# A change to a kernel

A Trainium2 kernel in raw Bass. Each change is traced through the code before it is run; then its result is given, and at the end why.

## The inputs

From the reference program:

~~~python
D_MODEL = 1024
BATCH = 1
SEQ = 1024
DEPTH = 1
GRID_W = 64
CTX_LEN = 256
MIX_DIM = D_MODEL
ATT_DIM = MIX_DIM // 2
CONV_DIM = MIX_DIM - ATT_DIM
HEAD_DIM = 64
N_HEADS = ATT_DIM // HEAD_DIM
NA_ROWS = 8
NA_COLS = 16
CONV_WIDTH = 31
D_FF = 4 * D_MODEL
IN_PROJ_DIM = 3 * ATT_DIM + 2 * CONV_DIM
N_MOD = 6
ROPE_BASE = 10000.0
EPS = 1e-6
MEM_LEN = 256
N_HEADS_MLA = 8
QK_NOPE_DIM = 64
QK_ROPE_DIM = 32
QK_HEAD_DIM = QK_NOPE_DIM + QK_ROPE_DIM
V_HEAD_DIM = 64
Q_LORA_RANK = 3 * D_MODEL // 8
KV_LORA_RANK = D_MODEL // 4
MLA_WIDTH = N_HEADS_MLA * V_HEAD_DIM
CONV_WIDTH_2 = D_MODEL // 2
CONV_K = 3
N_HEADS_MEM = 4
MEM_HEAD_DIM = 128
MEM_WIDTH = N_HEADS_MEM * MEM_HEAD_DIM
N_BRANCH = 3
Q_BLOCK = 128
IN_SIZES = (Q_LORA_RANK, KV_LORA_RANK, QK_ROPE_DIM,
            CONV_WIDTH_2, CONV_WIDTH_2, CONV_WIDTH_2,
            MEM_WIDTH,
            MLA_WIDTH, CONV_WIDTH_2, MEM_WIDTH,
            N_BRANCH * D_MODEL)
IN_WIDTH = sum(IN_SIZES)
def setup_inputs(seed=0):
    out = dict(first_inputs(seed))
    for name, value in second_inputs(seed + 1).items():
        if name != "x":
            out[name + "_2"] = value
    return out
def setup_inputs(seed=0):
    import zlib
    import numpy as np
    out = dict(_drawn_inputs(seed))
    spreads = {}
    factors = {'ctx': 2.682,
     'norm1_g': 8.0,
     'norm2_g': 5.147,
     'dw_bias': 8.0,
     'conv_ln_g': 8.0,
     'conv_ln_b': 8.0,
     'rpb': 6.693,
     'b_gate_2': 4.6,
     'q_norm_g_2': 8.0,
     'kv_norm_g_2': 7.921,
     'q_head_g_2': 8.0,
     'k_head_g_2': 8.0,
     'mem_norm_g_2': 8.0,
     'mem_q_g_2': 8.0,
     'mem_k_g_2': 8.0,
     'conv_b_2': 6.959}
    for name, (base, spread) in spreads.items():
        noise = np.random.default_rng([zlib.crc32(name.encode()), seed]).standard_normal(out[name].shape)
        drawn = base * np.exp(spread * noise) if base else spread * noise
        out[name] = __import__('jax').numpy.asarray(drawn.astype(out[name].dtype))
    for name, factor in factors.items():
        out[name] = (out[name] * factor).astype(out[name].dtype)
    return out
~~~

## The kernel

This version passes the check below. Parts that the changes do not touch are left out, as marked.

~~~python
from contextlib import ExitStack
import numpy as np
import concourse.bass as bass
from concourse import mybir
F32 = mybir.dt.float32
F32R = mybir.dt.float32r
I32 = mybir.dt.int32
ALU = mybir.AluOpType
ACT = mybir.ActivationFunctionType
AX = mybir.AxisListType.X
P = 128
T = 1024
TT = T // P
HALF = 512
D = 1024
KD = D // P
CTX = 256
EPS = 1e-6
W_GRID = 64
ROWS = T // W_GRID
HEADS = 8
HD = 64
NA_R, NA_C = 8, 16
TAPS = 31
# ... lines 25 to 30 left out
QK = 96
NOPE = 64
ROPE = 32
NQL, NKVL = 3, 2
MH = 4
EARLY_TAPS = 15
TABLE = 2 * W_GRID - 1
# ... lines 38 to 40 left out
for _name, _n in [("c", 16), ("b_ada", 48), ("norm1", 8), ("norm2", 8), ("final", 8), ("norm_2", 8),
                  ("memn", 8), ("ln_g", 4), ("ln_b", 4), ("dwb", 4), ("dww", 4 * TAPS), ("b_gate", 24),
                  ("qn", 3), ("kvn", 2), ("qh", 1), ("kh", 1), ("cw", 12), ("cb", 4), ("mq", 1), ("mk", 1),
                  ("invf", 1), ("sign", 1), ("khr", 1)]:
# ... lines 45 to 50 stand in the diff
N_UNITS = sum(n for _, n in STAGE_UNITS)
UNIT0 = {}
_at = 0
for _name, _n in STAGE_UNITS:
    UNIT0[_name] = _at
    _at += _n
ATTN_SPLIT = UNIT0["out1"] + 2
# ... lines 58 to 71 stand in the diff
        at = (nc.sbuf_base + 63) // 64 * 64
        return at, at + 43 * 1024 + 512
    base, arena = sbuf_map()
    def fixed(name, shape, offset, dt=F32):
        return nc.alloc_sbuf_tensor_at(name, [P, *shape], dt, offset=base + offset)
    def place(name, shape, kib, dt=F32):
        return nc.alloc_sbuf_tensor_at(name, [P, *shape], dt, offset=arena + int(kib * 1024))
    KIB = 1024
    w_raw = fixed("w_raw", [2, 1024], 0)
    w_hi = fixed("w_hi", [2, 1024], 8 * KIB, F32R)
    w_lo = fixed("w_lo", [2, 1024], 16 * KIB, F32R)
    tmp = fixed("tmp", [4, T], 24 * KIB)
# ... lines 84 to 91 stand in the diff
    a1, a1c, a2 = der[:, 64:72], der[:, 72:80], der[:, 80:88]
    silu_c = der[:, 88:104]
    qh_s, mq_s = der[:, 104:105], der[:, 105:106]
    one_col = der[:, 106:107]
    eps_col = der[:, 107:108]
# ... lines 97 to 100 left out
    ctx_sb = place("ctx_sb", [KD, CTX], 36)
    hc_hi = place("hc_hi", [KD, CTX], 44, F32R)
    hc_lo = place("hc_lo", [KD, CTX], 52, F32R)
# ... lines 104 to 126 left out
    x1 = place("x1", [KD, T], 128)
    h2_hi = place("h2_hi", [KD, T], 96, F32R)
    h2_lo = place("h2_lo", [KD, T], 32, F32R)
    ff_hi = place("ff_hi", [KD, T], 0, F32R)
    ff_lo = place("ff_lo", [KD, T], 64, F32R)
    q_h = place("q_h", [HEADS, T], 0)
    k_h = place("k_h", [HEADS, T], 64)
# ... lines 134 to 140 stand in the diff
    kv_lat = place("kv_lat", [NKVL, T], 128)
    k_pe = place("k_pe", [T], 136)
    cos2 = place("cos2", [T], 140)
    kvl_hi = place("kvl_hi", [NKVL, T], 144, F32R)
    kvl_lo = place("kvl_lo", [NKVL, T], 152, F32R)
# ... lines 146 to 153 left out
    hm_hi = place("hm_hi", [KD, CTX], 141, F32R)
    hm_lo = place("hm_lo", [KD, CTX], 149, F32R)
    m_k = place("m_k", [MH, CTX], 157)
    m_v = place("m_v", [2, HALF], 133)
    q_mem = place("q_mem", [MH, T], 0)
# ... lines 159 to 162 left out
    rs1_again = place("rs1_again", [T], 160)
    prob = nc.alloc_sbuf_tensor_at("prob", [P, 2, T], F32, offset=base + 24 * KIB)
    prob_t = nc.alloc_sbuf_tensor_at("prob_t", [P, 2, TT, P], F32, offset=base + 32 * KIB)
# ... lines 166 to 171 stand in the diff
        if tag in SHARED:
            name = f"{SHARED[tag][0]}_{what}"
        if name not in sems:
            sems[name] = nc.alloc_semaphore(name)
        return sems[name]
    def reach(e, name, value):
        tag, _, what = name.partition("_")
        if tag in SHARED:
            kind, before = SHARED[tag]
            value = value + sum(COUNTS.get(f"{t}_{what}", n) for t, n in before)
        e.wait_ge(sem(name), value)
    raw_loaded = [sem("raw_loaded_0"), sem("raw_loaded_1")]
    free = [sem("region_free_0"), sem("region_free_1")]
    unit_split, unit_done = sem("unit_split"), sem("unit_done")
    class Pos:
        def __init__(self):
            self.use = 0
            self.count = {}
# ... lines 190 to 192 left out
        def add(self, name, n=1):
# ... lines 194 to 198 left out
    def copy(e, dst, src, **kw):
        return e.activation(dst, src, ACT.Copy, **kw)
    def mm3(pe, dst, wh, wl, xh, xl, first, last):
        pe.matmul(dst, wh, xh, start=first, stop=False)
        pe.matmul(dst, wh, xl, start=False, stop=False)
        return pe.matmul(dst, wl, xh, start=False, stop=last)
    def project(pe, use, unit, xh, xl, nk, width=T, m=P, off=0, step=P, wait_k=None):
        r, s = use % 2, unit % 2
        pe.wait_ge(unit_split, unit + 1)
        wait_region(pe, use)
        for lo in range(0, width, HALF):
            n = min(HALF, width - lo)
            for k in range(nk):
                if wait_k is not None and lo == 0:
                    wait_k(k)
                w = slice(off + k * step, off + k * step + m)
                last = mm3(pe, region[0:m, r, lo:lo + n], w_hi[:, s, w], w_lo[:, s, w],
                           xh[:, k, lo:lo + n], xl[:, k, lo:lo + n], k == 0, k == nk - 1)
        return last
# ... lines 218 to 240 left out
    def project_tokens(pe, use, units, xh, xl, nk, tiles, cols, rhs):
        r = use % 2
        wait_region(pe, use)
        for i, t in enumerate(tiles):
            for k in range(nk):
                xs = slice(t * P, t * P + P)
                dst = region[:, r, i * cols:(i + 1) * cols]
                pe.matmul(dst, xh[:, k, xs], rhs(w_hi, k), start=(k == 0), stop=False)
# ... lines 249 to 254 stand in the diff
            for lo in range(0, width, HALF):
                n = min(HALF, width - lo)
# ... lines 257 to 259 left out
    class Chain:
        def __init__(self, e, name):
            self.e, self.s, self.n = e, sem(name), 0
# ... lines 263 to 266 left out
    def meet(e, pos, engines=2, wait=True):
        n = pos.add(f"meet{engines}")
        e.drain().then_inc(sem(f"stage_end_{engines}"), 1)
        if wait:
            reach(e, f"stage_end_{engines}", engines * n)
    def rms_act(e, ch, tag, src, nk, width, n, scale_from_ready=None, tmp=tmp, rs=3):
        for k in range(nk):
# ... lines 274 to 277 left out
            e.activation(tmp[:, k % 2, 0:width], src(k), ACT.Square).then_inc(sem(f"{tag}_sq"), 1)
        reach(e, f"{tag}_sqmm", nk)
        root_act(e, tag, tmp[:, rs, 0:width], aux[:, 0:width], n, eps_col)
    def root_act(e, tag, dst, src, n, eps):
        e.activation(dst, src, ACT.Sqrt, scale=1.0 / n, bias=eps).then_inc(sem(f"{tag}_root"), 1)
    def inverse_dve(e, tag, k, root):
        reach(e, f"{tag}_root", k)
        e.reciprocal(root, root).then_inc(sem(f"{tag}_rs"), 1)
        reach(e, f"{tag}_rs", k)
    def rms_pe(e, tag, nk, width, tmp=tmp):
        column_sums(e, tag, lambda k: tmp[:, k % 2], nk, width)
    def rms_dve(e, ch, tag, width, tmp=tmp, rs=3):
        inverse_dve(e, tag, 1, tmp[:, rs, 0:width])
    def norm_act(e, ch, tag, nk, width, hi, scale, bias, func=ACT.Identity, tmp=tmp):
        for k in range(nk):
            t = tmp[:, k % 2, 0:width]
            reach(e, f"{tag}_nm", k + 1)
# ... lines 295 to 301 stand in the diff
                            ALU.subtract).then_inc(sem(f"{tag}_lo"), 1)
# ... lines 303 to 309 stand in the diff
        reach(e, f"{tag}_lo", nk)
    def split_act(e, tag, k, dst, src):
        copy(e, dst, src).then_inc(sem(f"{tag}_hi"), 1)
# ... lines 313 to 346 left out
        for _ in range(N_ADA):
            pos.next_use()
        reach(e, "ada_tr", N_ADA)
        both = pv[:, 0, 0:32].rearrange("p (m two) -> p m two", two=2)
        ch(e.tensor_tensor(mod_x[:, 0:16], both[:, :, 0], sp_("b_ada", 16), ALU.add))
        ch(e.tensor_tensor(mod_c, both[:, :, 1], sp_("b_ada", 16), ALU.add))
        ch(e.scalar_tensor_tensor(out=a1, in0=mod_x[:, 8:16], scalar=1.0, in1=sp_("norm1", 8), op0=ALU.add, op1=ALU.mult))
        ch(e.scalar_tensor_tensor(out=a1c, in0=mod_c[:, 8:16], scalar=1.0, in1=sp_("norm1", 8), op0=ALU.add, op1=ALU.mult))
# ... lines 355 to 388 left out
        ch(e.scalar_tensor_tensor(out=a2, in0=mod_x[:, 32:40], scalar=1.0, in1=sp_("norm2", 8), op0=ALU.add, op1=ALU.mult))
# ... lines 390 to 443 left out
        def rotate(dst, src, done=None):
# ... lines 445 to 464 left out
        for _ in range(6):
# ... lines 466 to 482 left out
        def __init__(self, tag, heads, nkeys, bufs, score, v_of, store, bias=None, extra=None, beside_pe=None, beside_dve=None):
            self.beside_pe, self.beside_dve = beside_pe, beside_dve
            self.tag, self.n, self.nkeys, self.nkt = tag, heads * TT, nkeys, nkeys // P
            self.score, self.v_of, self.store, self.bias, self.extra = score, v_of, store, bias, extra
            self.split = min(self.nkt, 4)
            self.prob, self.prob_t = bufs
        def s(self, what):
            return sem(f"{self.tag}_{what}")
        def pe(self, e, pos):
            uses = {}
            def scores(i):
                use = uses[i] = pos.next_use()
                wait_region(e, use)
                self.score(e, i, region[:, use % 2]).then_inc(self.s("scored"), 1)
            def turn(i):
                reach(e, self.tag + "_prob", i + 1)
                if i:
                    reach(e, self.tag + "_pt_a", i)
                    if self.nkt > self.split:
                        reach(e, self.tag + "_pt_b", i)
                for b in range(self.nkt):
                    last = e.transpose(aux[:, b * P:(b + 1) * P], self.prob[:, i % 2, b * P:(b + 1) * P], ident[:])
                last.then_inc(self.s("turned"), 1)
            def values(i):
                reach(e, self.tag + "_pt_a", i + 1)
                if self.nkt > self.split:
                    reach(e, self.tag + "_pt_b", i + 1)
                if i >= 2:
                    reach(e, self.tag + "_stored", i - 1)
                if self.beside_pe:
                    self.beside_pe(e, i)
                for b in range(self.nkt):
                    last = e.matmul(pv[:, i % 2, 0:P], self.prob_t[:, i % 2, b], self.v_of(i, b),
                                    start=(b == 0), stop=(b == self.nkt - 1))
                last.then_inc(self.s("summed"), 1)
            for i in range(self.n + 3):
                if i < self.n:
                    scores(i)
                if 2 <= i < self.n + 2:
                    turn(i - 2)
                if i >= 3:
                    values(i - 3)
        def act(self, e, pos, ch):
            def exps(i):
                use = pos.next_use()
                src = self.prob[:, i % 2, 0:self.nkeys] if self.bias else region[:, use % 2, 0:self.nkeys]
                reach(e, self.tag + "_maxed", i + 1)
                if i >= 2:
                    reach(e, self.tag + "_turned", i - 1)
                if i >= 4:
                    reach(e, self.tag + "_stored", i - 3)
                e.activation(self.prob[:, i % 2, 0:self.nkeys], src, ACT.Exp, bias=neg_max[:, i % 4:i % 4 + 1],
                             accum_out=row_sum[:, i % 4:i % 4 + 1]).then_inc(self.s("prob"), 1)
                if not self.bias:
                    reach(e, self.tag + "_prob", i + 1)
                    e.sem_inc(free[use % 2], 1)
            def move(i):
                reach(e, self.tag + "_turned", i + 1)
                if i >= 2:
                    reach(e, self.tag + "_summed", i - 1)
                copy(e, self.prob_t[:, i % 2, 0:self.split], aux[:, 0:self.split * P].rearrange("p (b k) -> p b k", k=P))\
                    .then_inc(self.s("pt_a"), 1)
            for i in range(self.n + 2):
                if i >= 2:
                    move(i - 2)
                if i < self.n:
                    exps(i)
# ... lines 550 to 598 left out
        rows = slice(64 * (h % 2), 64 * (h % 2) + 64)
# ... lines 600 to 616 left out
        src, w = glu[:, j, k:k + T], sp_("dww", 1, j * TAPS + k)
# ... lines 618 to 623 left out
        tiles = HEADS * TT - 2
# ... lines 625 to 704 left out
    def out1_pe(e, pos):
        start_pair(e, pos, UNIT0["out1"], mix_hi, mix_lo, lambda k: reach(e, "lnn_lo", k - 3) if k >= 4 else None)
        for j in range(2, 8):
            use = pos.next_use()
            project(e, use, UNIT0["out1"] + j, mix_hi, mix_lo, KD).then_inc(unit_done, 1)
    def out1_dve(e, pos, ch):
        reach(e, "x_again", 16)
        for j in range(8):
            use = pos.next_use()
            e.wait_ge(unit_done, UNIT0["out1"] + j + 1)
            e.scalar_tensor_tensor(out=x1[:, j], in0=region[:, use % 2], scalar=mod_x[:, 16 + j:17 + j],
                                   in1=x1[:, j], op0=ALU.mult, op1=ALU.add).then_inc(free[use % 2], 1)
            e.wait_ge(free[use % 2], use // 2 + 1)
            if j:
# ... lines 719 to 721 left out
                e.tensor_tensor(tmp[:, 2], tmp[:, 2], tmp[:, j % 2], ALU.add).then_inc(sem("r2_acc"), 1)
    def out1_act(e, pos, ch):
        for j in range(8):
            use = pos.next_use()
            e.wait_ge(free[use % 2], use // 2 + 1)
# ... lines 727 to 739 stand in the diff
        with e.Fori(0, FF_GROUPS) as g:
# ... lines 741 to 743 left out
            def unit(n, xh, xl):
# ... lines 745 to 784 left out
    def mlp_dve(e, pos, ch):
        u0, c0 = UNIT0["mlp"], pos.use
        e.sem_inc(sem("nf_acc"), 1)
        with e.Fori(0, FF_GROUPS) as g:
# ... lines 789 to 792 left out
            for f in range(KD):
# ... lines 794 to 796 left out
                e.tensor_tensor(tmp[:, 2 + f % 2], tmp[:, f % 2], tmp[:, f % 2], ALU.mult).then_inc(sem("ff_sq"), 1)
# ... lines 798 to 800 left out
            for d in range(KD):
                e.wait_ge(unit_done, g * 16 + (u0 + KD + d + 1))
                e.scalar_tensor_tensor(out=x1[:, d], in0=region[:, d % 2], scalar=mod_x[:, 40 + d:41 + d],
                                       in1=x1[:, d], op0=ALU.mult, op1=ALU.add).then_inc(free[d % 2], 1)
                e.wait_ge(free[d % 2], g * 8 + (c0 + KD + d) // 2 + 1)
                if d:
                    for i in range(2):
# ... lines 808 to 810 left out
# ... lines 811 to 835 stand in the diff
        def sums(i):
            reach(e, "lat_sq", i + 1)
            for lo in range(0, T, HALF):
                dst = aux[:, lo:lo + HALF] if i < NQL else pv[:, lo // HALF]
                last = e.matmul(dst, ones[:], lat_sq[:, i % 2, lo:lo + HALF], start=(i in (0, NQL)), stop=(i in (NQL - 1, LATS - 1)))
            last.then_inc(sem("lat_mm"), 1)
        start_pair(e, pos, UNIT0["lat"], h2_hi, h2_lo, lambda k: reach(e, "n3_lo", k + 1))
        for j in range(2, 1 + LATS):
            use = pos.next_use()
            project(e, use, UNIT0["lat"] + j, h2_hi, h2_lo, KD).then_inc(unit_done, 1)
# ... lines 846 to 848 left out
    def lat_act(e, pos, ch):
        def table(which, dst):
            reach(e, "angle", which + 1)
            e.activation(dst[RR], tmp[RR, 2], ACT.Sin).then_inc(sem("table"), 1)
        use = pos.next_use()
# ... lines 854 to 857 left out
        for i in range(LATS):
# ... lines 859 to 861 left out
            copy(e, dst, region[:, use % 2]).then_inc(free[use % 2], 1)
# ... lines 863 to 865 left out
            e.activation(lat_sq[:, i % 2], dst, ACT.Square).then_inc(sem("lat_sq"), 1)
# ... lines 867 to 873 left out
        root_act(e, "rk", tmp[:, 2], pv[:].rearrange("p a b -> p (a b)"), P * NKVL, eps_col)
# ... lines 875 to 880 stand in the diff
        ch(e.tensor_copy(tmp[r, 0], pos_i[r]))
        ch(e.tensor_scalar(tmp[r, 0], tmp[r, 0], par[r, SMALL["invf"]:SMALL["invf"] + 1], None, ALU.mult))
# ... lines 883 to 905 left out
        ch(e.memset(cos2[0:NOPE], 1.0))
        ch(e.tensor_copy(cos2[QK:P], sin2[QK:P]))
# ... lines 908 to 992 stand in the diff
        for g in range(4):
            use = pos.next_use()
            last = project_tokens(e, use, None, kvl_hi, kvl_lo, NKVL, range(2 * g, 2 * g + 2), HALF,
# ... lines 996 to 1001 stand in the diff
# ... lines 1002 to 1008 left out
        for lo in (0, HALF):
# ... lines 1010 to 1106 left out
    def cv_dve(e, pos, ch):
        ch(e.memset(z_pad[:, 0:1], 0.0))
        ch(e.memset(z_pad[:, T + 1:T + 2], 0.0))
        for j in range(4):
# ... lines 1111 to 1116 left out
            e.tensor_tensor(z_pad[:, 1:T + 1], region[:, use % 2], tmp[:, 0], ALU.mult).then_inc(free[use % 2], 1)
            e.wait_ge(free[use % 2], use // 2 + 1)
            e.sem_inc(sem("cv_z"), 1)
# ... lines 1120 to 1125 left out
            e.tensor_tensor(tmp[:, 1], region[:, use % 2], tmp[:, 1], ALU.mult).then_inc(free[use % 2], 1)
# ... lines 1127 to 1131 left out
            e.tensor_tensor(tmp[:, 3], tmp[:, 1], tmp[:, 2], ALU.mult).then_inc(sem("cv_o"), 1)
# ... lines 1133 to 1142 stand in the diff
            u = UNIT0["mkv"] + 4 + 2 * p
            assert u % 2 == 0
# ... lines 1145 to 1147 left out
    def mv_act(e, pos):
        for p in range(2):
            use = pos.next_use()
            e.wait_ge(unit_done, UNIT0["mkv"] + 6 + 2 * p)
            copy(e, m_v[:, :, 256 * p:256 * p + 256],
                 region[:, use % 2, 0:512].rearrange("p (t c) -> p t c", c=256)).then_inc(free[use % 2], 1)
# ... lines 1154 to 1181 left out
    with nc.Block() as block:
# ... lines 1183 to 1210 left out
        def _(pool):
# ... lines 1212 to 1218 left out
            def split_range(a, b):
                with pool.Fori(a // 2, b // 2) as i:
                    for s in range(2):
                        pool.wait_ge(unit_done, i * 2 + (s - 1))
# ... lines 1223 to 1230 stand in the diff
            split(0, 1)
# ... lines 1232 to 1242 left out
        def _(act):
# ... lines 1244 to 1247 left out
            act.dma_start(ctx_sb[:], ctx_t).then_inc(sem("ctx_ld"), 16)
# ... lines 1249 to 1251 left out
            act.activation(silu_c, sp_("c", 16), ACT.Silu).then_inc(sem("silu_c"), 1)
# ... lines 1253 to 1264 left out
            act.dma_start(x1[:], x_t).then_inc(sem("x_again"), 16)
            act.dma_start(pos_i[RR], positions.partition_broadcast(P - NOPE)).then_inc(sem("pos_ld"), 16)
            turn_back_act(act, pos, "nt", mix_hi)
            ln_act(act, pos, ch)
# ... lines 1269 to 1288 stand in the diff
            meet(act, pos, 3)
# ... lines 1290 to 1308 left out
            meet(act, pos, 3)
# ... lines 1310 to 1316 stand in the diff
        @block.vector
        def _(dve):
# ... lines 1319 to 1321 left out
            rms_dve(dve, ch, "r1", T)
# ... lines 1323 to 1329 stand in the diff
            late_end_dve(dve, pos, ch)
            meet(dve, pos, 3)
            turn_back_dve(dve, pos, "nt", mix_hi, mix_lo)
# ... lines 1333 to 1351 stand in the diff
            mla.dve(dve, pos, ch)
# ... lines 1353 to 1360 left out
            meet(dve, pos, 3)
# ... lines 1362 to 1371 stand in the diff
            gate_dve(dve, pos, ch, "gm")
# ... lines 1373 to 1376 left out
            out2_dve(dve, pos, ch)
# ... lines 1378 to 1384 stand in the diff
            reach(pe, "r1_root", 1)
            rms_pe(pe, "rc", KD, CTX)
# ... lines 1387 to 1395 left out
            r2_pe(pe, pos)
# ... lines 1397 to 1405 stand in the diff
            gate_pe(pe, pos, "ga", "gattn", o_tok2)
# ... lines 1407 to 1430 left out
def _pad(a, width=1024):
# ... lines 1432 to 1434 left out
def _weight_units(a):
# ... lines 1436 to 1438 left out
    parts.append(np.stack([ub, ua], axis=1).reshape(8, P, 1024))
# ... lines 1440 to 1443 left out
    at = np.cumsum([0, 384, 256, 32, 512, 512, 512, 512, 512, 512, 512, 3072])
# ... lines 1445 to 1447 left out
    uq = a["w_uq_2"][0].reshape(384, HEADS, QK)
    uq = np.concatenate([uq, uq[:, :, 80:96], uq[:, :, 64:80]], axis=2).reshape(384, HEADS * P)
    uq = _blocks(uq, NQL, P)
    parts += [_pad(np.concatenate(list(uq[i:i + 2]), axis=-1))[None] for i in (0, 2, 4, 6)]
    ukv = a["w_ukv_2"][0].reshape(256, HEADS, 128)
    uk = np.concatenate([ukv[:, :, 0:64], np.zeros((256, HEADS, ROPE), np.float32)], axis=2).reshape(256, HEADS * QK)
    uk = _blocks(uk, NKVL, QK)
# ... lines 1455 to 1459 left out
        br = _blocks(w[0], 4, P)
# ... lines 1461 to 1466 left out
    parts.append(np.stack(cvs, axis=1).reshape(16, P, 1024))
    parts.append(branch(1, a["w_br_conv_2"]))
    mkv = a["w_mkv_2"][0].reshape(1024, MH, 2, P)
# ... lines 1470 to 1476 left out
def _small(a):
    rows = lambda v: np.concatenate([v.reshape(-1), np.zeros(P - v.size, np.float32)])[:, None]
# ... lines 1479 to 1482 left out
    qh, kh = a["q_head_g_2"].reshape(-1), a["k_head_g_2"].reshape(-1)
    c2 = np.stack([a["c"].reshape(KD, P), a["c_ctx"].reshape(KD, P)], axis=-1)
    cols = {
# ... lines 1486 to 1488 left out
        "ln_g": _features(a["conv_ln_g"][0]), "ln_b": _features(a["conv_ln_b"][0]), "dwb": _features(a["dw_bias"][0]),
# ... lines 1490 to 1496 stand in the diff
    }
    return np.ascontiguousarray(np.concatenate([cols[n] for n in SMALL], axis=1))
# ... lines 1499 to 1504 left out
    pos = np.stack([t // W_GRID, t % W_GRID]).astype(np.float32)
# ... lines 1506 to 1511 left out
    tiles = {v: t for t, v in reversed(list(enumerate(VARIANT)))}
# ... lines 1513 to 1524 left out
def kernel(**inputs):
# ... lines 1526 to 1541 left out
# ... lines 1542 to 1548 stand in the diff
    return got.transpose(1, 0, 2).reshape(D, T).T.reshape(1, T, D)
~~~

## The check

Each version is built for the chip and then run in the instruction-level simulator with its race detector on. The run must end, and the outputs must be finite and agree with the reference within bounds. A version can fail by a data race, a semaphore race, a deadlock, NaN or inf, wrong values, a read of memory that it has not written, or a refusal by the build. The simulator fills memory that was never written with NaN and refuses most reads of bytes that still belong to an earlier tile. The race detector takes semaphore waits and drains, with what follows from them, as order. Queue order serves between TensorE's matmuls and transposes, except in the row-tile case below; on another engine it does not order a compute instruction's write after an earlier compute instruction's read, whatever the distance. It also counts as data races, when nothing orders them, two engines on one PSUM bank and 32-partition quadrant, reads included; two matmuls from different row tiles of one tiling mode into one bank and quadrant; and two Pool instructions in which different Q7 cores both read or both write the same 16 partitions, the cores being counted from each operand's start partition. A wait on an engine's compute instruction covers its earlier compute instructions. Most reads of SBUF or PSUM bytes last written under another tensor's name are refused, padding included.

## Change 1, to the kernel above

~~~diff
--- before.py
+++ after.py
@@ -45,6 +45,7 @@
     SMALL[_name] = _at
     _at += _n
 N_SMALL = _at
+N_DERIVED = 144
 STAGE_UNITS = [("q", 4), ("k", 4), ("v", 4), ("u", 8), ("out1", 8), ("mlp", 16 * FF_GROUPS), ("lat", 6),
                ("uq", 4), ("uk", 3), ("uv", 1), ("gattn", 4), ("br0", 12), ("cv", 16), ("br1", 12),
                ("mkv", 8), ("qm", 4), ("gmem", 4), ("br2", 12), ("out2", 8)]
@@ -58,14 +59,12 @@
 KINDS = {
     "rms": [("r1", 8), ("rc", 8), ("lnv", 4), ("rm", 8)],
     "norm": [("n1", 8), ("nc", 8), ("lnn", 4), ("n2", 8), ("n3", 8), ("nq", 3), ("nk", 2), ("nm", 8)],
-    "head": [("hq", 8), ("hk", 8), ("mk", 4), ("qm", 4)],
     "att": [("na", 64), ("mla", 64), ("ma", 32)],
     "gate": [("ga", 4), ("gm", 4)],
     "branch": [("br0", 8), ("br1", 8), ("br2", 8)],
 }
 SHARED = {tag: (kind, stages[:i]) for kind, stages in KINDS.items() for i, (tag, _) in enumerate(stages)}
-COUNTS = {f"{tag}_{what}": 1 for tag, _ in KINDS["rms"] for what in ("root", "rs")} | {f"br{b}_part": 4 for b in range(3)} \
-    | {"hq_part": 4, "hk_part": 5}
+COUNTS = {f"{tag}_{what}": 1 for tag, _ in KINDS["rms"] for what in ("root", "rs")} | {f"br{b}_part": 4 for b in range(3)}
 def build(nc, x_t, ctx_t, mem_t, w_ada, w_ada_late, units, small, rope_c, rope_s, rpb_pad, mask, positions, out, x_spill,
           rs_spill):
     def sbuf_map():
@@ -84,8 +83,9 @@
     ident = fixed("ident", [P], 40 * KIB)
     ones = fixed("ones", [P], 40 * KIB + 512)
     par = fixed("par", [N_SMALL], 41 * KIB)
-    der = fixed("der", [256], 41 * KIB + (4 * N_SMALL + 31) // 32 * 32)
-    assert 4 * N_SMALL + 32 + 1024 <= 2560
+    pick = fixed("pick", [P], 43 * KIB)
+    der = fixed("der", [N_DERIVED], 41 * KIB + (4 * N_SMALL + 31) // 32 * 32)
+    assert 4 * N_SMALL + 32 + 4 * N_DERIVED <= 2 * KIB
     def sp_(name, n=1, k=0):
         return par[:, SMALL[name] + k:SMALL[name] + k + n]
     mod_x, mod_c = der[:, 0:48], der[:, 48:64]
@@ -134,7 +134,7 @@
     v2 = place("v2", [TT, HALF], 128)
     q_lat = place("q_lat", [NQL, T], 0)
     lat_sq = place("lat_sq", [2, T], 12)
-    rs1 = place("rs1", [T], 20)
+    rs1 = place("rs1", [T // 4], 20)
     ql_hi = place("ql_hi", [NQL, T], 64, F32R)
     ql_lo = place("ql_lo", [NQL, T], 76, F32R)
     k_turned = place("k_turned", [T], 92)
@@ -166,6 +166,7 @@
     region = nc.alloc_psum_tensor("region", [P, 2, T], F32)
     aux = nc.alloc_psum_tensor("aux", [P, T], F32)
     pv = nc.alloc_psum_tensor("pv", [P, 2, HALF], F32)
+    pv_flat = pv[:].rearrange("p a b -> p (a b)")
     sems = {}
     def sem(name):
         tag, _, what = name.partition("_")
@@ -249,6 +250,16 @@
                 pe.matmul(dst, xl[:, k, xs], rhs(w_hi, k), start=False, stop=False)
                 last = pe.matmul(dst, xh[:, k, xs], rhs(w_lo, k), start=False, stop=(k == nk - 1))
         return last
+    QTR = T // 4
+    def packed_sums(pe, dst, src, rows=P):
+        for q in range(4):
+            last = pe.matmul(dst[32 * q:32 * q + 32], ones[0:rows, 0:32], src[:, q * QTR:(q + 1) * QTR], start=True, stop=True)
+        return last
+    def spread(pe, dst, packed):
+        for q in range(4):
+            r = slice(32 * q, 32 * q + 32)
+            last = pe.matmul(dst[:, q * QTR:(q + 1) * QTR], pick[r], packed[r], start=True, stop=True)
+        return last
     def column_sums(pe, tag, src, nk, width, rows=P, ready=None):
         for k in range(nk):
             reach(pe, f"{tag}_sq", k + 1)
@@ -295,7 +306,7 @@
             e.activation(t, t, func, scale=scale(k), bias=bias(k) if bias else 0.0).then_inc(sem(f"{tag}_af"), 1)
             reach(e, f"{tag}_af", k + 1)
             copy(e, hi[:, k, 0:width], t).then_inc(sem(f"{tag}_hi"), 1)
-    def norm_dve(e, ch, tag, nk, width, src, hi, lo, tmp=tmp, rs=3):
+    def norm_dve(e, ch, tag, nk, width, src, hi, lo, tmp=tmp, rs=None):
         def low(k):
             reach(e, f"{tag}_hi", k + 1)
             e.tensor_tensor(lo[:, k, 0:width], tmp[:, k % 2, 0:width], hi[:, k, 0:width].bitcast(F32),
@@ -303,7 +314,8 @@
         for k in range(nk):
             if k >= 2:
                 reach(e, f"{tag}_lo", k - 1)
-            e.tensor_tensor(tmp[:, k % 2, 0:width], src(k), tmp[:, rs, 0:width], ALU.mult).then_inc(sem(f"{tag}_nm"), 1)
+            e.tensor_tensor(tmp[:, k % 2, 0:width], src(k), (tmp[:, 3] if rs is None else rs)[:, 0:width], ALU.mult)\
+                .then_inc(sem(f"{tag}_nm"), 1)
             if k:
                 low(k - 1)
         low(nk - 1)
@@ -727,13 +739,11 @@
             if j >= 3:
                 reach(e, "r2_acc", j - 2)
             e.activation(tmp[:, j % 2] if j else tmp[:, 2], x1[:, j], ACT.Square).then_inc(sem("r2_sq"), 1)
-    def sum_pe(e, src, dst):
-        for lo in range(0, T, HALF):
-            last = e.matmul(dst(lo), ones[:], src[:, lo:lo + HALF], start=True, stop=True)
-        return last
     def r2_pe(e, pos):
         reach(e, "r2_acc", KD - 1)
-        sum_pe(e, tmp[:, 2], lambda lo: aux[:, lo:lo + HALF]).then_inc(sem("r2_sqmm"), 1)
+        packed_sums(e, aux[:, 0:QTR], tmp[:, 2]).then_inc(sem("r2_sqmm"), 1)
+        reach(e, "r2_rs", 1)
+        spread(e, pv_flat, tmp[:, 3, 0:QTR]).then_inc(sem("r2_spread"), 1)
     def mlp_pe(e, pos):
         u0, c0 = UNIT0["mlp"], pos.use
         assert c0 % 2 == 0 and u0 % 2 == 0
@@ -811,25 +821,27 @@
                         e.tensor_tensor(tmp[:, 2 + i], tmp[:, 2 + i], tmp[:, i], ALU.add).then_inc(sem("nf_acc"), 1)
             reach(e, "nf_acc", g * 14 + 15)
         pos.use += 16 * FF_GROUPS
+    nf_a, nf_b = tmp[:, 3, 0:QTR], tmp[:, 3, QTR:2 * QTR]
     def nf_pe(e, pos):
         reach(e, "nf_acc", 14 * FF_GROUPS + 1)
-        sum_pe(e, tmp[:, 2], lambda lo: aux[:, lo:lo + HALF]).then_inc(sem("nf_sqmm"), 1)
-        sum_pe(e, tmp[:, 3], lambda lo: pv[:, lo // HALF]).then_inc(sem("nf_sqmm"), 1)
+        packed_sums(e, aux[:, 0:QTR], tmp[:, 2]).then_inc(sem("nf_sqmm"), 1)
+        packed_sums(e, aux[:, HALF:HALF + QTR], tmp[:, 3]).then_inc(sem("nf_sqmm"), 1)
+        reach(e, "nf_rs", 1)
+        spread(e, pv_flat, nf_b).then_inc(sem("nf_spread"), 1)
     def nf_dve(e, pos, ch):
-        reach(e, "nf_sqmm", 1)
-        e.tensor_scalar(tmp[:, 0], aux[:], 1.0 / D, EPS, ALU.mult, ALU.add).then_inc(sem("nf_a"), 1)
+        reach(e, "nf_sqmm", 2)
+        e.tensor_scalar(nf_a, aux[:, 0:QTR], 1.0 / D, EPS, ALU.mult, ALU.add).then_inc(sem("nf_a"), 1)
         reach(e, "nf_a", 1)
-        reach(e, "nf_sqmm", 2)
-        e.scalar_tensor_tensor(out=tmp[:, 3], in0=tmp[:, 0], scalar=EPS * D, in1=pv[:].rearrange("p a b -> p (a b)"),
+        e.scalar_tensor_tensor(out=nf_b, in0=nf_a, scalar=EPS * D, in1=aux[:, HALF:HALF + QTR],
                                op0=ALU.mult, op1=ALU.add).then_inc(sem("nf_b"), 1)
-        inverse_dve(e, "nf", 1, tmp[:, 3])
-        reach(e, "rs1_root", 1)
+        inverse_dve(e, "nf", 1, nf_b)
+        reach(e, "nf_spread", 1)
     def nf_act(e, pos, ch):
         reach(e, "nf_acc", 14 * FF_GROUPS + 1)
         e.dma_start(x_spill, x1[:]).then_inc(sem("spill"), 16)
         reach(e, "nf_b", 1)
-        e.activation(tmp[:, 3], tmp[:, 3], ACT.Sqrt, scale=1.0 / D).then_inc(sem("nf_root"), 1)
-        e.activation(rs1[:], tmp[:, 0], ACT.Sqrt).then_inc(sem("rs1_root"), 1)
+        e.activation(nf_b, nf_b, ACT.Sqrt, scale=1.0 / D).then_inc(sem("nf_root"), 1)
+        e.activation(rs1[:], nf_a, ACT.Sqrt).then_inc(sem("rs1_root"), 1)
     RR = slice(NOPE, P)
     LATS = NQL + NKVL
     def lat_pe(e, pos):
@@ -875,6 +887,7 @@
         norm_act(e, ch, "nk", NKVL, T, kvl_hi, lambda k: sp_("kvn", 1, k), None)
     def lat_dve(e, pos, ch):
         r = RR
+        reach(e, "rs1_root", 1)
         ch(e.reciprocal(rs1[:], rs1[:]))
         e.sem_inc(sem("rs1_ready"), 1)
         reach(e, "pos_ld", 16)
@@ -908,85 +921,113 @@
         inverse_dve(e, "rq", 1, tmp[:, 3])
         norm_dve(e, ch, "nq", NQL, T, lambda k: q_lat[:, k], ql_hi, ql_lo)
         inverse_dve(e, "rk", 1, tmp[:, 2])
-        norm_dve(e, ch, "nk", NKVL, T, lambda k: kv_lat[:, k], kvl_hi, kvl_lo, rs=2)
+        norm_dve(e, ch, "nk", NKVL, T, lambda k: kv_lat[:, k], kvl_hi, kvl_lo, rs=tmp[:, 2])
+    class Head:
+        def __init__(self, unit, off, last_of_unit, x, nk, m, rows, made, dst, finish, ready=None, before=None):
+            self.unit, self.off, self.last_of_unit, self.x, self.nk, self.m = unit, off, last_of_unit, x, nk, m
+            self.rows, self.made, self.dst, self.finish, self.ready, self.before = rows, made, dst, finish, ready, before
     class Heads:
-        def __init__(self, tag, units, x, nk, per_unit, heads, m, rows, from_psum, width, rs, ready=None):
-            self.tag, self.units, self.x, self.nk, self.per_unit, self.m = tag, UNIT0[units], x, nk, per_unit, m
-            self.heads, self.rows, self.from_psum, self.width, self.rs = heads, rows, from_psum, width, rs
-            self.ready = ready
-        def last_of_unit(self, h):
-            return h % self.per_unit == self.per_unit - 1 or h == self.heads - 1
-        def pe(self, e, pos):
-            tag, rows, width, m = self.tag, self.rows, self.width, self.m
+        def __init__(self, tag, heads, width, scale):
+            self.tag, self.heads, self.width, self.scale_at = tag, heads, width, scale
+            self.packed = width == T
+        def pe(self, e, pos, meanwhile=None):
+            tag, width = self.tag, self.width
             def sums(h):
                 reach(e, f"{tag}_sq", h + 1)
-                if h or tag != "hq":
-                    reach(e, f"{tag}_root", h)
-                for lo in range(0, width, HALF):
-                    n = min(HALF, width - lo)
-                    last = e.matmul(aux[:, lo:lo + n], ones[0:rows], tmp[0:rows, 2 + h % 2, lo:lo + n],
-                                    start=True, stop=True)
+                if h >= 2:
+                    reach(e, f"{tag}_root", h - 1)
+                rows, bank = self.heads[h].rows, (h % 2) * HALF
+                src = tmp[0:rows, 2 + h % 2]
+                if self.packed:
+                    last = packed_sums(e, aux[:, bank:bank + QTR], src, rows)
+                else:
+                    last = e.matmul(aux[:, bank:bank + width], ones[0:rows], src[:, 0:width], start=True, stop=True)
                 last.then_inc(sem(f"{tag}_ss"), 1)
-            for h in range(self.heads):
+            def spread_scale(h):
+                if self.packed:
+                    reach(e, f"{tag}_rs", h + 1)
+                    if h:
+                        reach(e, f"{tag}_sc", h)
+                    spread(e, pv_flat, self.scale_at[:, h % 2]).then_inc(sem(f"{tag}_spread"), 1)
+            for h, head in enumerate(self.heads):
                 use = pos.next_use()
-                last = project(e, use, self.units + h // self.per_unit, *self.x, self.nk, width=width, m=m,
-                               off=(h % self.per_unit) * self.nk * m, step=m,
-                               wait_k=(lambda k: self.ready(e, k)) if self.ready and h == 0 else None)
-                last.then_inc(unit_done if self.last_of_unit(h) else sem(f"{tag}_part"), 1)
+                last = project(e, use, head.unit, *head.x, head.nk, width=width, m=head.m, off=head.off, step=head.m,
+                               wait_k=(lambda k: head.ready(e, k)) if head.ready else None)
+                last.then_inc(unit_done if head.last_of_unit else sem(f"{tag}_part"), 1)
                 if h:
                     sums(h - 1)
-            sums(self.heads - 1)
+                if h >= 2:
+                    spread_scale(h - 2)
+            n = len(self.heads)
+            sums(n - 1)
+            spread_scale(n - 2)
+            if meanwhile:
+                meanwhile()
+            spread_scale(n - 1)
         def act(self, e, pos, ch):
-            tag, rows, width = self.tag, self.rows, self.width
+            tag, width = self.tag, self.width
             parts = 0
-            def scale(h):
+            packed_width = QTR if self.packed else width
+            def root(h):
                 reach(e, f"{tag}_ss", h + 1)
                 if h >= 2:
-                    reach(e, f"{tag}_sc", h - 1)
-                root_act(e, tag, self.rs[:, h % 2, 0:width], aux[:, 0:width], rows, eps_col)
-            for h in range(self.heads):
+                    reach(e, f"{tag}_spread" if self.packed else f"{tag}_sc", h - 1)
+                bank = (h % 2) * HALF
+                root_act(e, tag, self.scale_at[:, h % 2], aux[:, bank:bank + packed_width], self.heads[h].rows, eps_col)
+            for h, head in enumerate(self.heads):
                 use = pos.next_use()
-                if self.last_of_unit(h):
-                    e.wait_ge(unit_done, self.units + h // self.per_unit + 1)
+                if head.last_of_unit:
+                    e.wait_ge(unit_done, head.unit + 1)
                 else:
                     parts += 1
                     reach(e, f"{tag}_part", parts)
                 if h >= 2:
-                    reach(e, f"{tag}_sc", h - 1)
                     reach(e, f"{tag}_ss", h - 1)
-                n = self.from_psum
-                s = min(n, rows)
-                copy(e, tmp[0:n, h % 2, 0:width], region[0:n, use % 2, 0:width]).then_inc(free[use % 2], 1)
+                if head.before:
+                    head.before(e, h)
+                copy(e, head.dst[0:head.made], region[0:head.made, use % 2, 0:width]).then_inc(free[use % 2], 1)
                 e.wait_ge(free[use % 2], use // 2 + 1)
-                e.activation(tmp[0:s, 2 + h % 2, 0:width], tmp[0:s, h % 2, 0:width], ACT.Square).then_inc(sem(f"{tag}_sq"), 1)
-                if h + 1 < self.heads:
-                    scale(h)
-            scale(self.heads - 1)
-        def dve(self, e, pos, ch, dst, gain, table=None):
-            tag, width = self.tag, self.width
-            for h in range(self.heads):
+                s = min(head.made, head.rows)
+                e.activation(tmp[0:s, 2 + h % 2, 0:width], head.dst[0:s], ACT.Square).then_inc(sem(f"{tag}_sq"), 1)
+                if h:
+                    root(h - 1)
+            root(len(self.heads) - 1)
+        def dve(self, e, pos, ch):
+            tag = self.tag
+            def finish(h):
+                if self.packed:
+                    reach(e, f"{tag}_spread", h + 1)
+                rs = pv_flat if self.packed else self.scale_at[:, h % 2]
+                self.heads[h].finish(e, ch, self.heads[h].dst, rs)
+                e.sem_inc(sem(f"{tag}_sc"), 1)
+            for h in range(len(self.heads)):
                 pos.next_use()
-                inverse_dve(e, tag, h + 1, self.rs[:, h % 2, 0:width])
-                e.scalar_tensor_tensor(out=dst[:, h, 0:width], in0=tmp[:, h % 2, 0:width], scalar=gain,
-                                       in1=self.rs[:, h % 2, 0:width], op0=ALU.mult, op1=ALU.mult)\
-                    .then_inc(sem(f"{tag}_sc"), 1)
-                reach(e, f"{tag}_sc", h + 1)
-                if table is not None:
-                    ch(e.tensor_tensor(dst[:, h], dst[:, h], table, ALU.mult))
-    rs_h = place("rs_h", [2, T], 128)
-    q_heads = Heads("hq", "uq", (ql_hi, ql_lo), NQL, 2, HEADS, P, QK, P, T, rs_h,
-                    ready=lambda e, k: reach(e, "nq_lo", k + 1))
-    k_heads = Heads("hk", "uk", (kvl_hi, kvl_lo), NKVL, 3, HEADS, QK, QK, NOPE, T, rs_h,
-                    ready=lambda e, k: reach(e, "nk_lo", k + 1))
-    def hk_act(e, pos, ch):
-        for i in range(2):
-            e.activation(tmp[NOPE:QK, 2 + i], k_pe[NOPE:QK], ACT.Square).then_inc(sem("kpe_sq"), 1)
-        reach(e, "kpe_sq", 2)
-        k_heads.act(e, pos, ch)
-    def hk_dve(e, pos, ch):
-        for i in range(2):
-            ch(e.tensor_copy(tmp[RR, i], k_turned[RR]))
-        k_heads.dve(e, pos, ch, k_h, sp_("kh"))
+                inverse_dve(e, tag, h + 1, self.scale_at[:, h % 2])
+                if h:
+                    finish(h - 1)
+            finish(len(self.heads) - 1)
+    def scaled(gain, rows=P):
+        def finish(e, ch, dst, rs):
+            ch(e.scalar_tensor_tensor(out=dst[0:rows], in0=dst[0:rows], scalar=gain[0:rows], in1=rs[0:rows],
+                                      op0=ALU.mult, op1=ALU.mult))
+        return finish
+    def q_finish(e, ch, dst, rs):
+        scaled(qh_s)(e, ch, dst, rs)
+        ch(e.tensor_tensor(dst, dst, cos2[:], ALU.mult))
+    def k_finish(e, ch, dst, rs):
+        scaled(sp_("kh"), NOPE)(e, ch, dst, rs)
+        ch(e.tensor_tensor(dst[RR], k_turned[RR], rs[RR], ALU.mult))
+    def k_before(e, h):
+        e.activation(tmp[NOPE:QK, 2 + h % 2], k_pe[NOPE:QK], ACT.Square).then_inc(sem("kpe_sq"), 1)
+    head_scale = place("head_scale", [2, QTR], 160)
+    qk_heads = Heads("hd", [
+        Head(UNIT0["uq"] + h // 2, (h % 2) * NQL * P, h % 2 == 1, (ql_hi, ql_lo), NQL, P, QK, P, q_h[:, h], q_finish,
+             ready=(lambda e, k: reach(e, "nq_lo", k + 1)) if h == 0 else None) for h in range(HEADS)
+    ] + [
+        Head(UNIT0["uk"] + h // 3, (h % 3) * NKVL * QK, h % 3 == 2 or h == HEADS - 1, (kvl_hi, kvl_lo), NKVL, QK, QK, NOPE,
+             k_h[:, h], k_finish, ready=(lambda e, k: reach(e, "nk_lo", k + 1)) if h == 0 else None,
+             before=k_before if h < 2 else None) for h in range(HEADS)
+    ], T, head_scale)
     def uv_pe(e, pos):
         e.wait_ge(unit_split, UNIT0["uv"] + 1)
         s = UNIT0["uv"] % 2
@@ -996,6 +1037,7 @@
                                   lambda w, k: w[:, s, k * HALF:(k + 1) * HALF])
             last.then_inc(unit_done if g == 3 else sem("uv_part"), 1)
     def uv_act(e, pos, ch):
+        reach(e, "hd_sc", 2 * HEADS - 1)
         for g in range(4):
             use = pos.next_use()
             if g < 3:
@@ -1133,10 +1175,13 @@
             reach(e, "cv_hi", j + 1)
             e.tensor_tensor(o_lo[:, j], tmp[:, 3], o_hi[:, j].bitcast(F32), ALU.subtract).then_inc(sem("cv_lo"), 1)
         reach(e, "cv_lo", 4)
-    rs_m = place("rs_m", [2, T], 137)
-    mk_heads = Heads("mk", "mkv", (hm_hi, hm_lo), KD, 1, MH, P, P, P, CTX, place("rs_mk", [2, CTX], 161),
-                     ready=lambda e, k: reach(e, "nm_lo", k + 1))
-    qm_heads = Heads("qm", "qm", (h2_hi, h2_lo), KD, 1, MH, P, P, P, T, rs_m)
+    mem_scale = place("mem_scale", [2, QTR], 161)
+    mk_heads = Heads("mk", [
+        Head(UNIT0["mkv"] + h, 0, True, (hm_hi, hm_lo), KD, P, P, P, m_k[:, h], scaled(sp_("mk")),
+             ready=(lambda e, k: reach(e, "nm_lo", k + 1)) if h == 0 else None) for h in range(MH)], CTX, mem_scale)
+    qm_heads = Heads("qm", [
+        Head(UNIT0["qm"] + h, 0, True, (h2_hi, h2_lo), KD, P, P, P, q_mem[:, h], scaled(mq_s)) for h in range(MH)],
+        T, mem_scale)
     def mv_pe(e, pos):
         for p in range(2):
             use = pos.next_use()
@@ -1223,8 +1268,12 @@
                         split(i, s)
             pool.memset(one_col, 1.0).then_inc(sem("consts"), 1)
             pool.memset(ones[:], 1.0).then_inc(sem("consts"), 1)
+            pool.memset(pick[:], 0.0).then_inc(sem("consts"), 1)
             pool.memset(ident[:], 0.0).then_inc(sem("consts"), 1)
-            reach(pool, "consts", 3)
+            reach(pool, "consts", 4)
+            for q in range(4):
+                pool.memset(pick[32 * q:32 * q + 1], 1.0).then_inc(sem("consts"), 1)
+                reach(pool, "consts", 5 + q)
             pool.affine_select(out=ident[:], in_=ident[:], compare_op=ALU.not_equal, fill=1.0, base=0,
                                pattern=[[-1, P]], channel_multiplier=1).then_inc(sem("consts"), 1)
             split(0, 0)
@@ -1269,20 +1318,18 @@
             meet(act, pos, 3)
             out1_act(act, pos, ch)
             reach(act, "r2_sqmm", 1)
-            root_act(act, "r2", tmp[:, 3], aux[:], D, eps_col)
+            root_act(act, "r2", tmp[:, 3, 0:QTR], aux[:, 0:QTR], D, eps_col)
             norm_act(act, ch, "n2", KD, T, h2_hi, lambda k: a2[:, k:k + 1], lambda k: mod_x[:, 24 + k:25 + k])
             mlp_act(act, pos, ch)
             nf_act(act, pos, ch)
             norm_act(act, ch, "n3", KD, T, h2_hi, lambda k: both_g[:, k:k + 1], None)
             lat_act(act, pos, ch)
             reach(act, "rs1_ready", 1)
-            act.dma_start(rs_spill, rs1[0:1]).then_inc(sem("rs1_spill"), 16)
-            reach(act, "rs1_spill", 16)
+            for q in range(4):
+                act.dma_start(rs_spill[q:q + 1], rs1[32 * q:32 * q + 1]).then_inc(sem("rs1_spill"), 16)
+            reach(act, "rs1_spill", 64)
             meet(act, pos)
-            q_heads.act(act, pos, ch)
-            meet(act, pos)
-            hk_act(act, pos, ch)
-            meet(act, pos)
+            qk_heads.act(act, pos, ch)
             uv_act(act, pos, ch)
             meet(act, pos, 3)
             mla.act(act, pos, ch)
@@ -1310,7 +1357,7 @@
             gate_act(act, pos, ch, "gm", "gmem")
             meet(act, pos, 3)
             act.dma_start(x3[:], x_spill).then_inc(sem("x3_ld"), 16)
-            act.dma_start(rs1_again[:], rs_spill.rearrange("a t -> (a t)").partition_broadcast(P)).then_inc(sem("x3_ld"), 16)
+            act.dma_start(rs1_again[:], rs_spill.rearrange("q t -> (q t)").partition_broadcast(P)).then_inc(sem("x3_ld"), 16)
             branch_act(act, pos, ch, 2)
             meet(act, pos, 3)
             out2_act(act, pos, ch)
@@ -1323,7 +1370,7 @@
             ada_dve(dve, pos, ch)
             rms_dve(dve, ch, "rc", CTX, rs=2)
             norm_dve(dve, ch, "n1", KD, T, lambda k: x_sb[:, k], h_hi, h_lo)
-            norm_dve(dve, ch, "nc", KD, CTX, lambda k: ctx_sb[:, k], hc_hi, hc_lo, rs=2)
+            norm_dve(dve, ch, "nc", KD, CTX, lambda k: ctx_sb[:, k], hc_hi, hc_lo, rs=tmp[:, 2])
             proj1_dve(dve, pos, ch)
             meet(dve, pos, 3)
             na.dve(dve, pos, ch)
@@ -1333,19 +1380,17 @@
             ln_dve(dve, pos, ch)
             meet(dve, pos, 3)
             out1_dve(dve, pos, ch)
-            rms_dve(dve, ch, "r2", T)
-            norm_dve(dve, ch, "n2", KD, T, lambda k: x1[:, k], h2_hi, h2_lo)
+            rms_dve(dve, ch, "r2", QTR)
+            reach(dve, "r2_spread", 1)
+            norm_dve(dve, ch, "n2", KD, T, lambda k: x1[:, k], h2_hi, h2_lo, rs=pv_flat)
             mlp_dve(dve, pos, ch)
             nf_dve(dve, pos, ch)
-            norm_dve(dve, ch, "n3", KD, T, lambda k: x1[:, k], h2_hi, h2_lo)
+            norm_dve(dve, ch, "n3", KD, T, lambda k: x1[:, k], h2_hi, h2_lo, rs=pv_flat)
             for _ in range(6):
                 pos.next_use()
             lat_dve(dve, pos, ch)
             meet(dve, pos)
-            q_heads.dve(dve, pos, ch, q_h, qh_s, cos2[:])
-            meet(dve, pos)
-            hk_dve(dve, pos, ch)
-            meet(dve, pos)
+            qk_heads.dve(dve, pos, ch)
             for _ in range(4):
                 pos.next_use()
             meet(dve, pos, 3)
@@ -1362,10 +1407,10 @@
             rms_dve(dve, ch, "rm", CTX)
             norm_dve(dve, ch, "nm", KD, CTX, lambda k: mem_sb[:, k], hm_hi, hm_lo)
             meet(dve, pos, 3)
-            mk_heads.dve(dve, pos, ch, m_k, sp_("mk"))
+            mk_heads.dve(dve, pos, ch)
             pos.next_use(), pos.next_use()
             meet(dve, pos, 3)
-            qm_heads.dve(dve, pos, ch, q_mem, mq_s)
+            qm_heads.dve(dve, pos, ch)
             meet(dve, pos, 3)
             mem_att.dve(dve, pos, ch)
             meet(dve, pos, 3)
@@ -1378,7 +1423,7 @@
         @block.tensor
         def _(pe):
             pos = Pos()
-            reach(pe, "consts", 4)
+            reach(pe, "consts", 9)
             rms_pe(pe, "r1", KD, T)
             reach(pe, "silu_c", 1)
             ada_pe(pe, pos)
@@ -1397,9 +1442,7 @@
             mlp_pe(pe, pos)
             nf_pe(pe, pos)
             lat_pe(pe, pos)
-            q_heads.pe(pe, pos)
-            k_heads.pe(pe, pos)
-            uv_pe(pe, pos)
+            qk_heads.pe(pe, pos, meanwhile=lambda: uv_pe(pe, pos))
             meet(pe, pos, 3)
             mla.pe(pe, pos)
             meet(pe, pos, 3)
@@ -1490,7 +1533,7 @@
         "dww": a["dw_kernel"][0].reshape(TAPS, 4, P).transpose(2, 1, 0).reshape(P, 4 * TAPS),
         "b_gate": _features(a["b_gate_2"][0]), "qn": _features(a["q_norm_g_2"][0]), "kvn": _features(a["kv_norm_g_2"][0]),
         "qh": rows(np.concatenate([qh, qh[80:96], qh[64:80]])),
-        "kh": rows(np.concatenate([kh[0:NOPE], np.ones(P - NOPE, np.float32)])),
+        "kh": rows(kh),
         "khr": rows(np.concatenate([np.zeros(NOPE, np.float32), kh[NOPE:], kh[NOPE:]])),
         "cw": a["conv_w_2"][0].reshape(3, 4, P).transpose(2, 1, 0).reshape(P, 12), "cb": _features(a["conv_b_2"][0]),
         "mq": rows(a["mem_q_g_2"]), "mk": rows(a["mem_k_g_2"]), "invf": inv_col, "sign": sign_col,
@@ -1542,7 +1585,7 @@
     args = [nc.dram_tensor(n, v.shape, mybir.dt.from_np(v.dtype), kind="ExternalInput").ap() for n, v in arrays.items()]
     out = nc.dram_tensor("out_t", (P, KD, T), F32, kind="ExternalOutput").ap()
     spill = nc.dram_tensor("x_spill", (P, KD, T), F32).ap()
-    rs_spill = nc.dram_tensor("rs_spill", (1, T), F32).ap()
+    rs_spill = nc.dram_tensor("rs_spill", (4, T // 4), F32).ap()
     build(nc, *args, out, spill, rs_spill)
     r = _run(nc, [arrays], core_ids=[0])
     got = r.results[0]["out_t"]
~~~

### Trace

1. Hunks in order.
- `der` shrinks to 144 columns; `pick` is new at 43 KiB.
- The "head" kind leaves `KINDS` and `COUNTS`.
- `rs1` becomes [P, 256]; `pv_flat` views `pv` (2 banks).
- New `packed_sums` (column tiles, ones[rows,32]) and `spread` (row tiles, `pick[r]`).
- `norm_dve` takes `rs` as an operand.
- `r2_pe`, `nf_pe`, `nf_dve`, `nf_act` use packed sums in `aux`, spread into `pv`; semaphores `r2_spread`, `nf_spread`.
- `lat_dve` gains the `rs1_root` wait.
- `Heads` is rewritten: tag "hd", 16 heads, `head_scale`, `_spread`, `k_before`.
- `uv_act` waits on `hd_sc`; `mem_scale` serves mk and qm.
- Pool memsets `pick`; `consts` counts change.
- `rs_spill` is (4, 256), four DMAs; two `meet`s go on act and dve; `uv_pe` moves between spreads.
- Host `kh` is padded with zeros.

2. Space of `pick`. `sbuf_map` returns `at + 43 * 1024 + 512`. `pick` is 128 fp32 = 512 B at 43 KiB, so it ends exactly at the arena. N_SMALL = 16+48+40+12+124+24+3+2+1+1+12+4+5 = 292 columns = 1168 B, rounded to 1184. `der` adds 576 B: 1760 B, under 2048. The assert gives 1168+32+576 = 1776 ≤ 2048. Users of `der` past column 108 are left out.

3. Pool constants. Four memsets bring `consts` to 4, and `reach(pool, "consts", 4)` holds the row memsets. Each q raises it to 5+q and is waited on: 5, 6, 7, 8. `affine_select` makes 9, which matches `reach(pe, "consts", 9)`. Can the count be met by other increments? At 4 only the first four are issued, so no. One question remains under the Q7-core rule, with cores counted from each operand's start partition. `pick[32:33]` is written by core 0 in that count, while `pick[:]` wrote partitions 32–47 from core 2. The wait at 4 stands between them, and the row memsets are chained, so the pair is ordered. The use of `one_col` and any other waits on `consts` by act or dve would be in left-out lines.

4. `packed_sums` in `r2_pe`. `aux[:, 0:QTR]` is 256 fp32 = 1 KiB, inside the first `aux` bank. q=0 writes partitions 0–31 from `tmp[:, 2, 0:256]`; q=3 writes 96–127 from columns 768–1023. The stationary is `ones[0:128, 0:32]`, starting at partition 0 each time: one row tile, four column tiles. The Trainium skill, "PSUM — Partial Sum Buffer", states that different column tiles may share a bank on disjoint partitions, and that `first_mm` clears bits only in the quadrants written. So each `start=True` leaves the other quadrants alone. The reader `root_act(act, "r2", tmp[:, 3, 0:QTR], aux[:, 0:QTR], ...)` stands behind `reach(act, "r2_sqmm", 1)`, and dve's reciprocal behind `r2_root`. This part is ordered.

5. `spread` in `r2_pe`. After `reach(e, "r2_rs", 1)` comes `spread(e, pv_flat, tmp[:, 3, 0:QTR])`. Operands are `pick[r]` and `packed[r]` with r = 32q..32q+31, K=32, M=128, N=256. The Trainium skill, "TensorE: Matmul & The Clock Gate", says the row tile follows the start partition of lhsT and rhs, so q = 0..3 are row tiles 0, 32, 64, 96 of one tiling mode (32 rows by 128 columns). Destinations in `pv_flat`, a bank being 512 fp32:
- q=0: columns 0–255, bytes 0–1023, pv bank 0, partitions 0–127.
- q=1: columns 256–511, bytes 1024–2047, pv bank 0, partitions 0–127.
- q=2: columns 512–767, pv bank 1.
- q=3: columns 768–1023, pv bank 1.

Is there anything between q=0 and q=1? The loop body holds only `pe.matmul(...)`; only the last carries `.then_inc`, and no wait or drain is in the loop. The PSUM page states that different row tiles cannot use one bank at the same time, that software must synchronise them, and that disjoint columns of one bank and quadrant still collide. The check does not accept TensorE queue order across row tiles of one tiling mode in one bank and quadrant. So q=0 and q=1 are two unordered writes from different row tiles into pv bank 0, on all four quadrants, and q=2 with q=3 likewise into bank 1. Nothing closes this, and it does not depend on timing.

6. Reaching that point. Before `r2_pe` the changed code is the Pool prologue and the `rs=tmp[:, 2]` argument of `nc`, which names the same bytes as `rs=2` did. `r2_sqmm`, `r2_root`, `r2_rs` each reach 1 in a chain pe → act → dve → pe with no cycle. r2 is not in `KINDS["rms"]`, so no offset applies. The run arrives at the first `spread`.

7. Legality at build. `spread` and `packed_sums` use start partitions 0, 32, 64, 96, which the tile-position rule permits; the tensor page's remark on a quadrant-3 fault concerns `xbus_sel`, and it also records a 4×4 packing that ran. All operands are fp32 in SBUF. On dve, `tensor_tensor(tmp, x1, pv_flat)` has one PSUM input; `nf_dve`'s `scalar_tensor_tensor` has `nf_a` in SBUF and `aux` in PSUM, also one. `tensor_tensor(dst[RR], k_turned[RR], rs[RR])` starts at partition 64 throughout. Semaphores: hd, mk, qm each get their own set, about 7 apiece, plus two spreads, so roughly 16 more; the total cannot be formed from the printed lines.

8. nf stage. `nf_a` overwrites `tmp[:, 3, 0:256]`, which the second `packed_sums` reads; `reach(e, "nf_sqmm", 2)` comes first. dve reads `aux` before `nf_b` fires and act reads only SBUF. `lat_dve` rewrites `rs1` behind `rs1_root`. `spread(e, pv_flat, nf_b)` repeats the pattern of step 5.

9. Heads. `sums(h)` writes aux bank h%2 after `root` ≥ h−1, so root(h−2) has left that bank. `spread_scale(h)` waits `rs` ≥ h+1 and `sc` ≥ h, so finish(h−1) has left `pv`, given that `ch` waits before `sem_inc`; its body is left out. Cycle test for h=2: act's root(2) needs `spread` ≥ 1; pe issues spread_scale(0) after sums(1), needing `rs` ≥ 1 from root(0), which act issues in trip 1. No cycle. Last trip: `uv_act` waits `hd_sc` ≥ 15; finish(14) needs spread 15, issued before `uv_pe`, so it clears. Each `spread_scale` again carries the row-tile pair.

10. A further suspicion: `k_before` increments `kpe_sq`, and no printed line waits on it directly. The following copy's `free` wait on act covers earlier act instructions, so it completes before the Square that raises `hd_sq`. Its write to `tmp[64:96, 2]` at h=8 follows `ss` ≥ 7, after sums(6) read that slot. Later k heads write only rows 0–63, so rows 64–95 survive.

11. Spill. Row 32q of `rs1` holds tokens 256q..256q+255; `"q t -> (q t)"` restores token order, and four DMAs give 64.

12. Weighing. The row-tile pair in `spread` is met on every schedule, first in `r2_pe` at pv bank 0, ahead of the nf and head stages. A refusal at build for semaphore count or a 96-partition tile would come earlier but is not shown by the printed lines. The forecast is a data race reported as a PSUM bank conflict between the q=0 and q=1 matmuls.

Verdict before the run: it fails with a data race (chance of passing: 4 in 100).

### Result

The version failed with a data race.

~~~text
PsumBankConflict: PSUM bank conflict (core 0): PE WRITE(pv) and the earlier PE WRITE(pv) both use PSUM bank 6, partitions 0-31, and nothing orders them: the earlier instruction is PE instruction #3229 and engine PE is only synchronized with PE instructions through #3228. PSUM collision: two Tensor Engine matmuls from different row tiles (stationary operands at SBUF partitions 0 and 32, tiling mode 32x128) write the same PSUM bank quadrant (partitions 0-127 and 0-127) without ordering. The PE array runs different row tiles of one tiling mode concurrently; on trn2 this is NRT error 1004 (PSUM_COLLISION) at 4 or more fp32 columns per matmul and silently wrong sums at 1-2 columns.
Prior Instruction I-9867 :  PE Matmult wait:S[r2_rs]>=1 out=[dt.float32@pv_set:[[1024, 128], [1, 256]]] in=[dt.float32@tmp_52_set+3072:[[4096, 32], [1, 256]], dt.float32@pick_56_set:[[128, 32], [1, 128]]] start_tensor_calc=True stop_tensor_calc=True tile_size=(32, 128) tile_position=(0, 0) 
Current Instruction I-9868 :  PE Matmult out=[dt.float32@pv_set+256:[[1024, 128], [1, 256]]] in=[dt.float32@tmp_52_set+134144:[[4096, 32], [1, 256]], dt.float32@pick_56_set+4096:[[128, 32], [1, 128]]] start_tensor_calc=True stop_tensor_calc=True tile_size=(32, 128) tile_position=(32, 0) 
~~~

## Trying a fix

Step 5 found this fault. The message's pair is `spread` in `r2_pe`: PE instructions #3229 (I-9867) at tile position (0, 0) and I-9868 at (32, 0), both writing `pv` in PSUM bank 6. A repair must supply a completion wait before the second write to each bank; placing it in `spread` also mends the `nf_b` and head calls.

~~~diff
--- before.py
+++ after.py
@@ -256,8 +256,14 @@
             last = pe.matmul(dst[32 * q:32 * q + 32], ones[0:rows, 0:32], src[:, q * QTR:(q + 1) * QTR], start=True, stop=True)
         return last
+    spreads = []
     def spread(pe, dst, packed):
-        for q in range(4):
+        spreads.append(dst)
+        for q in (0, 2, 1, 3):
+            if q == 1:
+                reach(pe, "spread_tile", len(spreads))
             r = slice(32 * q, 32 * q + 32)
             last = pe.matmul(dst[:, q * QTR:(q + 1) * QTR], pick[r], packed[r], start=True, stop=True)
+            if q == 2:
+                last.then_inc(sem("spread_tile"), 1)
         return last
     def column_sums(pe, tag, src, nk, width, rows=P, ready=None):
~~~

Matmuls 0 and 2 write different banks. The wait on matmul 2 covers both, so matmuls 1 and 3 each follow the earlier write to their bank. Each call adds one increment and one higher wait, and no printed `spread` call is inside a `Fori`. One more semaphore is allocated, probably within the limit. The larger risk is a fault in the rewritten heads that the first stop hid, though their printed waits appear to close. Chance of passing: 77 in 100.

The patched version passed the check.

The run confirms that the waits in `spread` clear the check in all its calls, and that the heads hold no further fault it can see; the patched version was not run on a chip. The patch cures the fault. It gives up overlap between the first two matmuls, q=0 and q=2, and the last two, q=1 and q=3, though each pair may still run together. A wait is not the only possible repair, as the try's word "must" suggests: four full-height stationary operands, each with ones only in row 32q, would keep the matmuls in one row tile.

## Why change 1 failed

The rule that decides the case is in the Trainium skill, "PSUM — Partial Sum Buffer": different row tiles may not write one bank and quadrant at once. That page records error 1004 from 4 fp32 columns up. These matmuls have 256 each, so a chip would be harmed too (not run).

Before the change, `sum_pe` used the whole of `ones[:]` as its stationary operand. Every matmul there was one full-height row tile, for which queue order holds.

The trace in hindsight. Step 5 decided it, naming the reported pair, q=0 and q=1.

Step 7 miscounts semaphores: "about 7 apiece" and "roughly 16 more". The printed lines give hd 7, mk 5 and qm 6, plus 2 spreads, less the 6 shared ones: 14 more. The patched version adds one to that. Step 6 omits the shrunk `der` and the rewritten default of `rs` from the code changed before `r2_pe`. Step 9's "Each `spread_scale`" is too wide: `mk_heads` has width CTX, so `packed` is false there and it issues no spread.

Steps 2, 3 and 9 rested on left-out lines: the users of `der`, any other `consts` waits, the body of `ch`.

The build doubts are settled, since the run reached `spread`. The repeats named in steps 8 and 9 go through the same function, so the patched version lacks them. Steps 9 to 11 are borne out in the simulator alone.

To carry over. When a change slices matmul operands at different start partitions (0, 32, 64, 96), work out the PSUM bank and quadrants of each output. Two matmuls from different row tiles of one tiling mode that write one bank and quadrant, even at disjoint columns, need a completion wait or a drain between them; otherwise give them separate banks or quadrants, or one common row tile.
